# A change to a kernel

A Trainium2 kernel in raw Bass. Each change is traced through the code before it is run; then its result is given, and at the end why.

## The inputs

From the reference program:

~~~python
D_MODEL = 1024
BATCH = 1
SEQ = 512
DEPTH = 1
CHUNK = 64
Q_BLOCK = 128
HEAD_DIM = 64
H_DIFF = 4
H_FOX = 6
H_CHUNK = 6
N_PREV_CHUNKS = 8
REL_CLIP = 128
D_FF = 2816
CONV_WIDTH = 3
PLE_DIM = 256
EPS = 1e-6
NEG_INF = -1e30
W_DIFF = H_DIFF * HEAD_DIM
W_FOX = H_FOX * HEAD_DIM
W_CHUNK = H_CHUNK * HEAD_DIM
MIX_WIDTH = W_DIFF + W_FOX + W_CHUNK
IN_SIZES = (W_DIFF,) * 5 + (W_FOX,) * 3 + (H_FOX,) + (W_CHUNK,) * 3
IN_COLS = sum(IN_SIZES)
IN_SPLITS = tuple(int(c) for c in np.cumsum(IN_SIZES)[:-1])
ALIBI_SLOPES = tuple(2.0 ** (-8.0 * (h + 1) / H_DIFF) for h in range(H_DIFF))
SSD_EXPAND = 2
D_SSD = SSD_EXPAND * D_MODEL
SSD_HEADDIM = 64
SSD_HEADS = D_SSD // SSD_HEADDIM
SSD_GROUPS = 8
SSD_STATE = 128
SSD_CONV = 4
SSD_CHUNK = 128
D_XBC = D_SSD + 2 * SSD_GROUPS * SSD_STATE
POOL_WINDOWS = (2, 4, 8, 16)
POOL_GROUPS = len(POOL_WINDOWS)
D_POOL = D_MODEL
POOL_GDIM = D_POOL // POOL_GROUPS
N_BRANCHES = 2
N_EXPERTS = 64
TOP_K = 8
N_EXPERT_GROUPS = 8
def setup_inputs(seed=0):
    out = dict(first_inputs(seed))
    for name, value in second_inputs(seed + 1).items():
        if name != "x":
            out[name + "_2"] = value
    return out
def setup_inputs(seed=0):
    import zlib
    import numpy as np
    out = dict(_drawn_inputs(seed))
    spreads = {}
    factors = {'rel_bias': 3.892,
     'ln_ple': 3.96,
     'norm_mix_g_2': 6.093,
     'conv_b_2': 48.312,
     'D_skip_2': 64.0,
     'ssd_norm_g_2': 51.416,
     'pool_scale_2': 20.559,
     'final_norm_g_2': 7.783,
     'conv_b': 3.03,
     'norm_ffn_g_2': 8.0,
     'router_bias_2': 8.0}
    for name, (base, spread) in spreads.items():
        noise = np.random.default_rng([zlib.crc32(name.encode()), seed]).standard_normal(out[name].shape)
        drawn = base * np.exp(spread * noise) if base else spread * noise
        out[name] = __import__('jax').numpy.asarray(drawn.astype(out[name].dtype))
    for name, factor in factors.items():
        out[name] = (out[name] * factor).astype(out[name].dtype)
    return out
~~~

## The kernel

This version passes the check below. Parts that the changes do not touch are left out, as marked.

~~~python
import math
from contextlib import ExitStack
import concourse.bass as bass
from concourse import mybir
P = 128
T = 512
D = 1024
KD = D // P
TT = T // P
HD = 64
N_DIFF, N_FOX, N_CHUNK = 4, 6, 6
HEADS = N_DIFF + N_FOX + N_CHUNK
FF = 2816
FT = FF // P
# ... lines 15 to 21 left out
E = 64
EG = 8
FE = 256
# ... lines 25 to 34 left out
SHAPE_SIZES = [("ident", P), ("ones_d", P), ("ones_g", P), ("ones_h", P), ("tri", P), ("ones", P),
# ... lines 36 to 38 left out
def places(sizes):
    at, found = 0, {}
    for name, n in sizes:
        found[name] = (at, n)
        at += n
    return found, at
COLS, N_COLS = places(COLUMN_SIZES)
SHAPES, N_SHAPES = places(SHAPE_SIZES)
NSLOT = 3
# ... lines 48 to 50 left out
TOP = 8
HALF_ROWS = P // 2
MAX_HALVES = 2 * P // 2
MAX_BLOCKS = MAX_HALVES // 2
PAD_ROW = T
Y_ROWS = T + P
def two_blocks(nc, A, out_T, u_rows, y_rows):
# ... lines 58 to 63 left out
    with ctx:
# ... lines 65 to 67 left out
        def S(name):
            if name not in sems:
                sems[name] = ctx.enter_context(nc.semaphore(name))
            return sems[name]
        cols = sb("cols", [P, N_COLS])
        shp_at = -(-nc.sbuf_base // 32) * 32
        shp = sb("shp", [P, N_SHAPES])
# ... lines 75 to 85 left out
        banks = [ctx.enter_context(nc.psum_tensor(f"bank{i}", [P, 512], f32)) for i in range(8)]
# ... lines 87 to 105 left out
        def const(name):
            a, n = SHAPES[name]
            return shp[:, a:a + n]
        ident, ones, tri = const("ident"), const("ones"), const("tri")
# ... lines 110 to 169 left out
        moe = lay(0, gu=(4, 2 * KD * FE), dn=(4, 2 * D))
        moe.update(lay(4 * KD * FE, ut=(TT, D), choice=(TT, TOP, E), prod=(TT, TOP, E)))
        assert moe["end"] == 8 * KD * FE
        moe.update(lay(8 * KD * FE + 4 * D, OHb=(2, TOP, 2 * MAX_BLOCKS), OHs=(2, TOP, P)))
        assert moe["end"] == 8 * KD * FE + 8 * D
        moe.update(lay(moe["end"], sgu=(KD, 512), sdn=(2, D)))
        assert moe["end"] <= late["end"]
        moe.update(lay(moe["end"], ssg=(2, FE), sup=(2, FE), shid=(2, FE), shT=(2, 2 * P), sc=(TT, E), ch=(TT, E), mk=(TT, E),
                       left=(TT, E), sel=(TT, E), start=(TT, E), best=(TT, E), gone=(TT, 4, EG), nb=(E,), bend=(E,),
                       gsum=(TT, EG), gtop=(TT, EG), gf=(TT, EG), gm=(TT, EG), gneg=(TT, EG), top=(TT, TOP), ef=(TT, TOP),
                       wk=(TT, TOP), wsum=(TT,), place=(TT * TOP,), blk=(TT, TOP), spot=(TT, TOP), val=(TT, TOP),
                       hidT=(2, 2 * P), wcol=(2,), idx=(MAX_BLOCKS,), ws=(MAX_BLOCKS,), out=(MAX_BLOCKS,),
                       shift=(2,), loads=(2 * MAX_BLOCKS,)))
        moe["X"] = hn[:, 0:4, :].rearrange("p (a b) n -> p a (b n)", a=2)
        moe["xT"] = hn[:, 4:8, :].rearrange("p (a b) n -> p a (b n)", a=2)
        moe["y"] = moe["sy"] = sq.rearrange("p (a b) n -> p a (b n)", a=2)
        moe["sg"] = inv[:, 0, :].rearrange("p (a f) -> p a f", f=FE)
# ... lines 187 to 205 stand in the diff
        def ints(name, n, dt):
            return ctx.enter_context(nc.sbuf_tensor(name, [P, n], dt))
        gix = ints("gix", TT * 8, u32)
        eix = ints("eix", TT * TOP, u32)
        place_i, slot_i = ints("place_i", TT * TOP, i32), ints("slot_i", TT * TOP, i32)
        block_i = ints("block_i", TT * TOP, i32)
        rows_in = [ints(f"rows_in{i}", 1, u32) for i in range(2)]
        rows_out = [ints(f"rows_out{i}", 1, u32) for i in range(2)]
        rows_load = [ints(f"rows_load{i}", 2, u32) for i in range(2)]
        NORMS = {"n1": 0, "n2": 1, "n3": 2, "n4": 3, "n5": 4, "n6": 5}
        NORM_OUT = {"n1": 0, "n2": 1, "n3": 2, "n5": 3, "n6": 4}
        N_QK = 20
        PRODUCTS, _ = places([("z", N_QK + 5 * TT + 1), ("wo", KD), ("up", 2 * FT), ("down", 12), ("ple", 2 * KD),
                              ("x", 9), ("pool", KD), ("ssd", 6 * SG), ("gates", 16), ("ssd_out", 4),
                              ("pool_out", KD), ("wo2", KD), ("router", 1)])
# ... lines 221 to 228 stand in the diff
        HALF = PANEL // 2
        SLOT_AT = [s * PANEL for s in range(NSLOT)] + [s * HALF for s in range(4)]
        def slot(i, w):
            v = arena[:, SLOT_AT[SLOT_OF[i]]:SLOT_AT[SLOT_OF[i]] + KD * w]
            return v.rearrange("p (k n) -> p k n", n=w)
        def rows(W, k0, k1, c0, c1):
            return W[k0 * P:k1 * P, c0:c1].rearrange("(k p) n -> p k n", p=P)
        def add_panel(copies, semaphore, value, chosen=None, after=None):
# ... lines 237 to 242 left out
            PANELS.append(([(slot(i, w)[:, 0:b - a, d0:d0 + c1 - c0], rows(W, a, b, c0, c1))
                            for W, a, b, c0, c1, w, d0 in copies], semaphore, value))
# ... lines 245 to 247 left out
        Z_PANELS = [(0, 256), (256, 512), (512, 768), (768, 1024), (1024, 1280), (1280, 1536), (1536, 1792),
# ... lines 249 to 272 left out
        for half in range(2):
# ... lines 274 to 287 left out
        for half in range(2):
# ... lines 289 to 295 left out
        for half in range(2):
# ... lines 297 to 320 left out
        last = {s: [i for i in IN2 if SLOT_OF[i] == NSLOT + s][-1] for s in range(4)}
        FREED = {0: [last[0], last[1]], 1: [last[2], last[3]], 2: [IN2[-1]]}
        br_panel = len(PANELS)
        for half in range(2):
# ... lines 325 to 329 left out
        for half in range(2):
            add_panel(one(A["w_br_pool"], 0, KD, 512 * half, 512 * half + 512), S("product"), PRODUCTS["pool_out"] + 4 * half + 4)
        wo2_panel = len(PANELS)
        for half in range(2):
            add_panel(one(A["w_out_2"], 0, KD, 512 * half, 512 * half + 512), S("product"), PRODUCTS["wo2"] + 4 * half + 4)
        router_panel = add_panel(one(A["w_router"], 0, KD, 0, E), S("product"), PRODUCTS["router"] + 1)
        ARRIVED, counted = [], [0] * len(SLOT_AT)
        for i, (copies, _, _) in enumerate(PANELS):
            counted[SLOT_OF[i]] += 16 * len(copies)
            ARRIVED.append(counted[SLOT_OF[i]])
        W_UNITS, _ = places([("z", len(Z_PANELS)), ("wo", 4), ("up", FT), ("down", 12), ("ple", 4), ("in2", len(IN2_UNITS)),
                             ("pool_out", 4), ("wo2", 4)])
        W_UNITS = {name: first for name, (first, _) in W_UNITS.items()}
        W_LOW, _ = places([("z", len(Z_PANELS)), ("wo", 4), ("up", FT), ("down", 12), ("ple", 4), ("in2", len(IN2_TILES)),
                           ("pool_out", 4), ("wo2", 4)])
        W_LOW = {name: first for name, (first, _) in W_LOW.items()}
        def in2_part(u, of):
            n, width, _ = IN2_UNITS[u]
# ... lines 348 to 392 left out
        UNITS, MAPS = [], []
        for hh in range(HEADS):
            for qt in range(TT):
                first = len(MAPS)
# ... lines 397 to 404 left out
        def table(hh, qt):
            if hh < N_DIFF:
                whole = att["tab_diff"][:, hh, :]
            elif hh < N_DIFF + N_FOX:
                whole = const("causal")
# ... lines 410 to 414 left out
        def _(sp):
            for i, (copies, _, _) in enumerate(PANELS):
                for j in BEFORE[i]:
                    if j >= 0:
                        sp.wait_ge(PANELS[j][1], PANELS[j][2])
                for dst, src in copies:
                    sp.dma_start(dst, src).then_inc(S(f"panel_in_slot{SLOT_OF[i]}"), 16)
            sp.wait_ge(S("mixed"), 3 * KD)
# ... lines 423 to 449 stand in the diff
                for n in range(2):
                    sp.dma_start(acc[n][:, tt, :], y_rows[n * Y_ROWS + tt * P:n * Y_ROWS + (tt + 1) * P, :])\
                      .then_inc(S(f"panel_in_slot{tt}"), 16)
            for k in range(KD):
                sp.wait_ge(S("norm_out"), KD * NORM_OUT["n6"] + k + 1)
                sp.dma_start(out_T[k * P:(k + 1) * P, :], hn[:, k, :]).then_inc(S("stored"), 16)
            sp.wait_ge(S("stored"), 16 * KD)
        @block.gpsimd
        def _(pool_eng):
            pool_eng.dma_start(cols[:, :], A["cols"]).then_inc(S("cols_in"), 16)
            for k in range(4):
                pool_eng.dma_start(h[:, 2 * k:2 * k + 2, :],
                                   A["x_T"][2 * k * P:(2 * k + 2) * P, :].rearrange("(k p) n -> p k n", p=P))\
                        .then_inc(S(f"x_in{k}"), 16)
                if k == 0:
                    pool_eng.dma_start(shp[:, :], A["shape_consts"]).then_inc(S("shp_in"), 16)
# ... lines 466 to 471 left out
            for f in range(N_CHUNK):
                pool_eng.dma_start(att["tab_chunk"][:, f, :], A["rel_rows"][f]).then_inc(S("rel_in"), 16)
# ... lines 474 to 490 left out
            pool_eng.dma_start(ple["pT"], A["p_T"].rearrange("(k p) n -> p k n", p=P)).then_inc(S("p_in"), 16)
# ... lines 492 to 520 left out
            def gather(b, p):
                pool_eng.tensor_copy(rows_in[p][:, :], moe["idx"][:, bass.ds(b, 1)]).then_inc(S("rows_known"), 1)
                pool_eng.wait_ge(S("rows_known"), b + 1)
                pool_eng.nop(nofuse=True)
                pool_eng.indirect_dma_start(moe["X"][:, p, :], None, u_rows[0:T, :], bass.IndirectOffsetOnAxis(rows_in[p][:, :], 0),
                                            bounds_check=T - 1, oob_is_err=False).then_inc(S(f"x_gathered{p}"), 16)
            def scatter(b, p, added):
                pool_eng.tensor_copy(rows_out[p][:, :], moe["out"][:, bass.ds(b, 1)]).then_inc(S("rows_back"), 1)
                pool_eng.wait_ge(S("rows_back"), b + 1)
                pool_eng.wait_ge(S("y_copied"), b * 2 + (2 * TT + 2))
                pool_eng.wait_ge(S(f"y_added{1 - p}"), added * 16)
                pool_eng.nop(nofuse=True)
                pool_eng.indirect_dma_start(y_rows, bass.IndirectOffsetOnAxis(rows_out[p][:, :], 0), moe["y"][:, p, :], None,
# ... lines 534 to 581 stand in the diff
            scatter(pairs_but_one * 2, 0, pairs)
            scatter(pairs_but_one * 2 + 1, 1, pairs + 1)
        @block.tensor
        def _(pe):
            def product(out, w, rhs, nk, first=True, last=True):
                for k in range(nk):
                    ins = nc.tensor.matmul(out, w(k), rhs(k), start=first and k == 0, stop=last and k == nk - 1)
                return ins
            def split_product(out, w_high, w_low, x_high, x_low, ready=None):
                for k in range(KD):
                    if ready is not None:
                        ready(k)
                    for n, (w, x) in enumerate(((w_high(k), x_high(k)), (w_high(k), x_low(k)), (w_low(k), x_high(k)))):
# ... lines 595 to 608 left out
            def staged_product(t, tile, x_high, x_low, first, order=lambda k: k):
                if t == 0:
                    for n in range(2):
                        out, w_high, w_low = tile(n)
                        high_pass(out, w_high, w_low, x_high,
                                  (lambda k: pe.wait_ge(S("x_high"), first + order(k) + 1)) if n == 0 else None)
                out, w_high, w_low = tile(t)
                if t < 2:
                    return low_pass(out, w_high, x_low,
                                    (lambda k: pe.wait_ge(S("x_low"), first + order(k) + 1)) if t == 0 else None)
# ... lines 619 to 667 left out
            def scores(u):
                hh, qt, first, n = UNITS[u]
                r = HD * (hh % 2)
                W = P * (qt + 1)
# ... lines 672 to 684 left out
            def transposes(u):
                hh, qt, first, n = UNITS[u]
# ... lines 687 to 802 left out
            ins.then_inc(S("pe_made"), 1)
# ... lines 804 to 929 left out
            def score_transposes():
# ... lines 931 to 934 left out
                ins.then_inc(S("pe_made"), 1)
            def row_transposes(tt):
                for half in range(2):
# ... lines 938 to 940 left out
                    for q in range(4):
                        ins = nc.tensor.transpose(bank[:, q * P:(q + 1) * P], hn[:, 4 * half + q, tt * P:(tt + 1) * P],
                                                  ident)
# ... lines 944 to 949 left out
            def shared_transposes(tt):
                pe.wait_ge(S("sh_hid"), tt + 1)
                if tt == 0:
                    pe.wait_ge(S("act_made"), ACT_MADE["sc_done"])
                if tt >= 1:
                    pe.wait_ge(S("sh_hT"), tt)
# ... lines 956 to 961 stand in the diff
            def shared_down(tt):
                pe.wait_ge(S("sh_hT"), tt + 1)
                for half in range(2):
                    if tt >= 2:
                        pe.wait_ge(S("y_copied"), 2 * (tt - 2) + half + 1)
                    else:
                        pe.wait_ge(S("ut_done"), 2 * TT)
# ... lines 969 to 975 stand in the diff
                pe.wait_ge(S("selected"), 1)
                sel = moe["sel"].rearrange("p t e -> p (t e)")
                nc.tensor.matmul(banks[3][:, 0:TT * E], const("before"), sel, start=True, stop=False)
                for back in range(1, TT):
                    nc.tensor.matmul(banks[3][:, back * E:TT * E], ones, sel[:, 0:(TT - back) * E], start=False,
                                     stop=back == TT - 1)
                for tt in range(TT):
# ... lines 983 to 1003 stand in the diff
                    ins = nc.tensor.matmul(banks[3][:, 0:2 * MAX_BLOCKS], moe["OHs"][:, tt % 2, k, :],
                                           moe["OHb"][:, tt % 2, k, :], start=tt == 0 and k == 0,
                                           stop=tt == TT - 1 and k == TOP - 1)
# ... lines 1007 to 1013 left out
            shared_up(1)
            counts()
# ... lines 1016 to 1025 stand in the diff
            for tt in range(TT):
                table(tt)
            shared_transposes(3)
            shared_down(3)
            pe.wait_ge(S("sh_hT"), TT)
            def block_transposes(b, p, gathers):
                pe.wait_ge(S(f"x_gathered{p}"), gathers * 16)
                for half in range(2):
                    for q in range(4):
                        c = (4 * half + q) * P
                        ins = nc.tensor.transpose(banks[half][:, q * P:(q + 1) * P], moe["X"][:, p, c:c + P], ident)
                    ins.then_inc(S("moe_tr"), 1)
            def rows_of(ap, lane):
# ... lines 1039 to 1051 stand in the diff
                        gate_up = moe["gu"][:, 2 * p + c, :].rearrange("p (t k n) -> p t k n", t=2, n=FE)
                        ins = nc.tensor.matmul(rows_of(out, c), columns_of(moe["xT"][:, p, :], k, c), gate_up[:, :, k, :],
                                               start=k == 0, stop=k == KD - 1)
                ins.then_inc(S("up_through"), 1)
            def hidden_transposes(b, p):
                pe.wait_ge(S("moe_hid"), b + 1)
                for f in range(2):
                    ins = nc.tensor.transpose(banks[4][:, f * P:(f + 1) * P],
                                              moe["hid"][:, p, :].rearrange("p (r f) -> p f r", f=2)[:, f, :], ident)
                ins.then_inc(S("moe_ht"), 1)
            def block_down(b, p, loads):
                pe.wait_ge(S("hT_done"), b + 1)
                pe.wait_ge(S(f"down_in{p}"), loads * 32)
                for half in range(2):
                    pe.wait_ge(S("y_copied"), b * 2 + (2 * TT + half - 1))
                    for k in range(2):
                        for c in range(2):
                            at = k * D + 512 * half
                            ins = nc.tensor.matmul(rows_of(banks[5 + half], c), columns_of(moe["hidT"][:, p, :], k, c),
# ... lines 1071 to 1092 stand in the diff
            pe.wait_ge(S("acc_added"), TT)
            for d in range(KD):
                if d >= 7:
                    pe.wait_ge(S("h_done"), 4 * KD + d - 6)
                for tt in range(TT):
                    ins = nc.tensor.transpose(banks[d % 7][:, tt * P:(tt + 1) * P], acc[0][:, tt, d * P:(d + 1) * P], ident)
# ... lines 1099 to 1101 left out
        def _(act):
# ... lines 1103 to 1112 left out
            def shifted(name, first):
                for k in range(KD):
                    act.wait_ge(S("norm_mul"), KD * (NORMS[name] - NORMS["n4"]) + k + 1)
                    nc.scalar.activation(hn[:, k, :], hn[:, k, :], ACT.Identity,
                                         bias=mod[:, first + k:first + k + 1]).then_inc(S("norm_out"), 1)
# ... lines 1118 to 1175 left out
            def exponentials(u):
                hh, qt, first, n = UNITS[u]
# ... lines 1178 to 1182 left out
            def transposed(u):
                hh, qt, _, _ = UNITS[u]
# ... lines 1185 to 1202 left out
            def high_weights(name, u, *free):
                if u % 2 == 0:
                    panel_here(act, {"wo": wo_panel, "ple": gate_panel, "pool_out": bp_panel, "wo2": wo2_panel}[name] + u // 2)
                if free:
                    act.wait_ge(*free)
# ... lines 1208 to 1320 left out
            act.wait_ge(S("pe_made"), PE_MADE["tok_ready"])
# ... lines 1322 to 1423 left out
            nc.scalar.activation(SCORES_T, banks[0][0:E, :], ACT.Sigmoid).then_inc(S("act_made"), 1)
            def row_tiles(tt):
# ... lines 1426 to 1432 left out
                act.dma_start(u_rows[tt * P:(tt + 1) * P, :], moe["ut"][:, tt, :]).then_inc(S("u_stored"), 16)
# ... lines 1434 to 1472 left out
            def block_rows(b, p):
                for half in range(2):
                    act.wait_ge(S("moe_tr"), b * 2 + (half + 1))
                    nc.scalar.activation(moe["xT"][:, p, 512 * half:512 * half + 512], banks[half][:, :], ACT.Copy)\
                      .then_inc(S("xT_done"), 1)
            def block_gate(b, p):
# ... lines 1479 to 1485 stand in the diff
            block_rows(1, 1)
            block_gate(0, 0)
            with act.Fori(1, pairs) as i:
# ... lines 1489 to 1491 left out
            block_gate(pairs_but_one * 2 + 1, 1)
            squares("n6", lambda k: (S("h_done"), 4 * KD + k + 1))
        @block.vector
        def _(dve):
            steps = 0
            def counted_step(ins):
                nonlocal steps
                steps += 1
                ins.then_inc(S("vector_step"), 1)
            def steps_done():
                dve.wait_ge(S("vector_step"), steps)
            def step(ins):
                counted_step(ins)
                steps_done()
# ... lines 1506 to 1512 left out
            def low_parts(high, first):
                for k in range(KD):
                    dve.wait_ge(S("x_high"), first + k + 1)
# ... lines 1516 to 1562 left out
            def logits(u):
                hh, qt, first, n = UNITS[u]
                W = P * (qt + 1)
# ... lines 1566 to 1575 left out
            def probabilities(u):
                hh, qt, m, n = UNITS[u]
                W = P * (qt + 1)
# ... lines 1579 to 1630 left out
            for i in range(2 * FT):
# ... lines 1632 to 1635 left out
                for back in (1, 2):
# ... lines 1637 to 1639 left out
                    dve.wait_ge(S("taps"), 2 * i + back)
# ... lines 1641 to 1698 left out
            for i in range(KD):
# ... lines 1700 to 1703 left out
                cur, back, a = x, 1, 0
                while back < w:
# ... lines 1706 to 1708 left out
                    cur, back, a = nxt, 2 * back, 1 - a
# ... lines 1710 to 1845 left out
            iota = const("iota")
            groups = lambda ap: ap.rearrange("p t (g e) -> p (t g) e", e=E // EG)
            over = lambda ap: ap.rearrange("p t g -> p (t g)").unsqueeze(2).to_broadcast([P, TT * EG, E // EG])
            flat = lambda ap: ap.rearrange("p t e -> p (t e)")
            ch, mk, best, gsum, gm, gneg = (moe[name] for name in ("ch", "mk", "best", "gsum", "gm", "gneg"))
            counted_step(nc.vector.tensor_scalar(moe["shift"][:, 0:1], const("row"), float(HALF_ROWS), float(Y_ROWS), ALU.is_ge,
                                                 ALU.mult))
# ... lines 1853 to 1861 stand in the diff
              .then_inc(S("ch_done"), 1)
            dve.wait_ge(S("ch_done"), 1)
            for tt in range(TT):
                for g in range(EG):
                    counted_step(nc.vector.max(best[:, tt, 8 * g:8 * g + 8], ch[:, tt, 8 * g:8 * g + 8]))
            steps_done()
            step(nc.vector.tensor_tensor(flat(gsum), groups(best)[:, :, 0], groups(best)[:, :, 1], ALU.add))
            for tt in range(TT):
                counted_step(nc.vector.max(moe["gtop"][:, tt, :], gsum[:, tt, :]))
            steps_done()
            for tt in range(TT):
                counted_step(nc.vector.max_index(gix[:, tt * EG:(tt + 1) * EG], moe["gtop"][:, tt, :], gsum[:, tt, :]))
            steps_done()
            step(nc.vector.tensor_copy(flat(moe["gf"]), gix[:, :]))
            step(nc.vector.tensor_tensor(moe["gone"], moe["gf"][:, :, 0:4].unsqueeze(3).to_broadcast([P, TT, 4, EG]),
                                         iota[:, 0:EG].unsqueeze(1).unsqueeze(1).to_broadcast([P, TT, 4, EG]),
# ... lines 1878 to 1907 left out
            dve.wait_ge(S("pe_made"), PE_MADE["counted"])
# ... lines 1909 to 1913 left out
            step(nc.vector.tensor_tensor(pcol("bstart"), moe["bend"], moe["nb"], ALU.subtract))
            step(nc.vector.scalar_tensor_tensor(moe["start"], pcol("bstart").unsqueeze(1).to_broadcast([P, TT, E]),
                                                float(HALF_ROWS), banks[3][:, 0:TT * E].rearrange("p (t e) -> p t e", e=E),
                                                ALU.mult, ALU.add))
            step(nc.vector.tensor_scalar(pcol("pairs"), moe["bend"][:, E - 1:E], -1.0, None, ALU.add))
            step(nc.vector.tensor_copy(place_i[:, 0:1], pcol("pairs")))
            step(nc.vector.tensor_scalar(block_i[:, 0:1], place_i[:, 0:1], 2, None, ALU.arith_shift_right))
            step(nc.vector.tensor_copy(pcol("pairs"), block_i[:, 0:1]))
            step(nc.vector.tensor_scalar(pcol("fourth"), pcol("pairs"), 1.0, None, ALU.add))
            step(nc.vector.scalar_tensor_tensor(pcol("half"), pcol("lane"), pcol("fourth"), pcol("pos"), ALU.mult, ALU.add))
            step(nc.vector.tensor_scalar(pcol("back"), pcol("half"), -1.0, None, ALU.add))
            for name, at in (("expert", "half"), ("last", "back")):
                step(nc.vector.tensor_scalar(pcol("junk"), moe["bend"], pcol(at), None, ALU.is_le, ALU.add,
                                             accum_out=pcol(name)))
            for name in ("expert", "last"):
                step(nc.vector.tensor_scalar(pcol(name), pcol(name), float(E - 1), None, ALU.min))
            counted_step(nc.vector.tensor_tensor(pcol("new"), pcol("expert"), pcol("last"), ALU.not_equal))
# ... lines 1931 to 1947 stand in the diff
            counted_step(nc.vector.tensor_copy(pcol("at"), block_i[:, :]))
            counted_step(nc.vector.tensor_copy(flat(moe["spot"]), slot_i[:, :]))
            step(nc.vector.tensor_scalar(pcol("minus"), pcol("fourth"), -2.0, None, ALU.mult))
            for j in range(1, 4):
                step(nc.vector.tensor_scalar(pcol("fourths"), pcol("fourth"), float(j), None, ALU.mult))
                step(nc.vector.tensor_scalar(pcol(f"in{j}"), pcol("at"), pcol("fourths"), None, ALU.is_ge))
            blk, spot, in1, in2 = flat(moe["blk"]), flat(moe["spot"]), pcol("in1"), pcol("in2")
            step(nc.vector.tensor_tensor(in1, in1, pcol("in3"), ALU.add))
            step(nc.vector.tensor_tensor(blk, in1, in2, ALU.add))
            step(nc.vector.scalar_tensor_tensor(blk, blk, pcol("minus"), in2, ALU.mult, ALU.add))
            step(nc.vector.scalar_tensor_tensor(blk, pcol("at"), 2.0, blk, ALU.mult, ALU.add))
            step(nc.vector.tensor_tensor(in1, in1, in2, ALU.subtract))
            step(nc.vector.scalar_tensor_tensor(spot, in1, float(HALF_ROWS), spot, ALU.mult, ALU.add))
            step(nc.vector.scalar_tensor_tensor(moe["val"], moe["spot"], -1.0,
# ... lines 1962 to 1975 stand in the diff
                by_block = lambda ap: ap[:, tt, :].unsqueeze(2).to_broadcast([P, TOP, MAX_BLOCKS])
                tokens_part, weights_part = (moe["OHb"][:, tt % 2, :, j * MAX_BLOCKS:(j + 1) * MAX_BLOCKS] for j in range(2))
                counted_step(nc.vector.tensor_tensor(moe["OHs"][:, tt % 2, :, :],
                                                     moe["spot"][:, tt, :].unsqueeze(2).to_broadcast([P, TOP, P]),
                                                     iota.unsqueeze(1).to_broadcast([P, TOP, P]), ALU.is_equal))
                step(nc.vector.tensor_tensor(tokens_part, by_block(moe["blk"]),
                                             iota[:, 0:MAX_BLOCKS].unsqueeze(1).to_broadcast([P, TOP, MAX_BLOCKS]),
                                             ALU.is_equal))
# ... lines 1984 to 1987 left out
            nc.vector.tensor_copy(moe["ws"], banks[3][:, MAX_BLOCKS:2 * MAX_BLOCKS]).then_inc(S("blocks_known"), 1)
            nc.vector.tensor_scalar(moe["idx"], banks[3][:, 0:MAX_BLOCKS], const("pad_row"), None, ALU.add)\
              .then_inc(S("blocks_known"), 1)
            dve.wait_ge(S("blocks_known"), 2)
            nc.vector.tensor_scalar(moe["out"], moe["idx"], moe["shift"][:, 0:1], None, ALU.add)\
              .then_inc(S("blocks_known"), 1)
            def block_hidden(b, p):
                dve.wait_ge(S("moe_sg"), b + 1)
                nc.vector.tensor_tensor(moe["hid"][:, p, :], moe["sg"][:, p, :], banks[2 + p][:, FE:2 * FE], ALU.mult)\
# ... lines 1997 to 2000 left out
            def block_out(b, p, added):
                dve.wait_ge(S("w_known"), b + 1)
                dve.wait_ge(S(f"y_added{p}"), added * 16)
                for half in range(2):
                    dve.wait_ge(S(("moe_y", "down_through")[half]), b + (1 + 2 * half))
                    nc.vector.tensor_scalar(moe["y"][:, p, 512 * half:512 * half + 512], banks[5 + half][:, :],
                                            moe["wcol"][:, p:p + 1], None, ALU.mult).then_inc(S("y_copied"), 1)
            steps_done()
# ... lines 2009 to 2015 stand in the diff
            with dve.Fori(1, pairs) as i:
                for b, p in ((i * 2 + (-1), 1), (i * 2, 0)):
                    block_hidden_T(b + (-1), 1 - p)
                    block_hidden(b, p)
                    block_out(b + (-1), 1 - p, i)
            block_hidden_T(pairs_but_one * 2, 0)
            block_hidden(pairs_but_one * 2 + 1, 1)
            block_out(pairs_but_one * 2, 0, pairs)
            block_hidden_T(pairs_but_one * 2 + 1, 1)
            block_out(pairs_but_one * 2 + 1, 1, pairs)
            for tt in range(TT):
                dve.wait_ge(S(f"panel_in_slot{tt}"), counted[tt] + 32)
# ... lines 2028 to 2034 left out
def shape_constants(np):
    p = np.arange(P)[:, None]
    j = np.arange(P)[None, :]
    key = np.arange(T)[None, :] - (T - P)
    parts = {
# ... lines 2040 to 2052 left out
        "iota": np.tile(j * 1.0, (P, 1)),
# ... lines 2054 to 2058 left out
def kernel(**inputs):
# ... lines 2060 to 2101 left out
    feed, A = {}, {}
    for name, a in arrays.items():
        feed[f"in_{name}"] = np.ascontiguousarray(a)
        A[name] = nc.dram_tensor(f"in_{name}", a.shape, mybir.dt.from_np(a.dtype), kind="ExternalInput").ap()
# ... lines 2106 to 2111 left out
~~~

## The check

Each version is built for the chip and then run in the instruction-level simulator with its race detector on. The run must end, and the outputs must be finite and agree with the reference within bounds. A version can fail by a data race, a semaphore race, a deadlock, NaN or inf, wrong values, a read of memory that it has not written, or a refusal by the build. The simulator fills memory that was never written with NaN and refuses most reads of bytes that still belong to an earlier tile.

## Change 1, to the kernel above

~~~diff
--- before.py
+++ after.py
@@ -187,19 +187,14 @@
         moe["hid"] = inv[:, 1, :].rearrange("p (a f) -> p a f", f=FE)
         moe["zero"] = moe["prod"].rearrange("p t k e -> p (t k e)")[:, 0:D]
         inv_flat = inv.rearrange("p a n -> p (a n)")
-        PLAN_COLS, _ = places([(name, 1) for name in ("lane", "pos", "free", "pairs", "minus", "half", "back", "expert", "last",
-                                                      "new", "first", "needed", "key", "fourth", "fourths", "runs",
-                                                      "rows")] +
-                              [("bstart", E), ("junk", E), ("order", P), ("in1", TT * TOP), ("in2", TT * TOP),
+        PLAN_COLS, _ = places([(name, 1) for name in ("lane", "pos", "pairs", "minus", "half", "back", "expert", "last", "new",
+                                                      "first", "fourth", "fourths", "rows")] +
+                              [("bstart", E), ("junk", E), ("in1", TT * TOP), ("in2", TT * TOP),
                                ("in3", TT * TOP), ("at", TT * TOP)])
         def pcol(name):
             at, width = PLAN_COLS[name]
             return inv_flat[:, at:at + width]
-        PLAN_ROWS, plan_rows = places([("expert", P), ("lane", P), ("free", P), ("needed", MAX_BLOCKS), ("runs", 1),
-                                       ("pairs", 1)])
-        PLAN = {name: first for name, (first, _) in PLAN_ROWS.items()}
-        assert PLAN["pairs"] < 512
-        plan = shp[:, SHAPES["dist"][0]:SHAPES["dist"][0] + plan_rows].bitcast(mybir.dt.int32)
+        plan = shp[:, SHAPES["dist"][0]:SHAPES["dist"][0] + 1].bitcast(mybir.dt.int32)
         SCORES_T = sq[0:E, 0, :]
         acc = [lay(n * TT * D, acc=(TT, D))["acc"] for n in range(2)]
         u32, i32 = mybir.dt.uint32, mybir.dt.int32
@@ -221,8 +216,7 @@
         PRODUCTS = {name: first for name, (first, _) in PRODUCTS.items()}
         ACT_MADE = {name: n + 1 for n, name in enumerate(("lam_exp", "fg_ln", "c_act", "expA", "dt_ln", "dtp_done",
                                                           "tok_done", "scores", "sc_done"))}
-        PE_MADE = {name: n + 1 for n, name in enumerate(("tok_ready", "sc_ready", "counted", "runs_counted",
-                                                         "loads_made", "plan_in_rows"))}
+        PE_MADE = {name: n + 1 for n, name in enumerate(("tok_ready", "sc_ready", "counted", "runs_counted"))}
         PREPARED = {"halved": 0, "lam_dot": 1, "subln": 3, "neg_lam": 4, "tables": 5}
         PANELS = []
         SLOT_OF, BEFORE, latest = [], [], [-1] * NSLOT
@@ -423,27 +417,9 @@
             sp.dma_start(moe["sgu"][:, :, 0:FE], A["ws_gate"].rearrange("(k p) n -> p k n", p=P)).then_inc(S("shared_in"), 16)
             sp.dma_start(moe["sgu"][:, :, FE:2 * FE], A["ws_up"].rearrange("(k p) n -> p k n", p=P)).then_inc(S("shared_in"), 16)
             sp.dma_start(moe["sdn"], A["ws_down"].rearrange("(k p) n -> p k n", p=P)).then_inc(S("shared_in"), 16)
-            def load_run(m, first=False):
-                e = sp.value_load(plan[0:1, bass.ds(m + PLAN["expert"], 1)], min_val=0, max_val=E - 1)
-                lane = sp.value_load(plan[0:1, bass.ds(m + PLAN["lane"], 1)], min_val=0, max_val=3)
-                free = sp.value_load(plan[0:1, bass.ds(m + PLAN["free"], 1)], min_val=1, max_val=MAX_BLOCKS)
-                for name, dst in (("we_gate", moe["gu"][:, :, 0:KD * FE]), ("we_up", moe["gu"][:, :, KD * FE:2 * KD * FE])):
-                    if not first:
-                        sp.wait_ge(S(f"{name}_in"), m * 16)
-                    sp.wait_ge(S("up_through"), free)
-                    sp.nop(nofuse=True)
-                    sp.dma_start(dst[:, bass.ds(lane, 1), :].rearrange("p a f -> p (a f)"),
-                                 A[name][bass.ds(e, 1)].rearrange("a (p k) n -> p (a k n)", k=KD))\
-                      .then_inc(S(f"{name}_in"), 16)
-            sp.wait_ge(S("u_stored"), 16 * TT)
-            sp.wait_ge(S("plan_known"), 1)
-            runs = sp.value_load(plan[0:1, PLAN["runs"]:PLAN["runs"] + 1], min_val=2, max_val=MAX_HALVES)
-            pairs_but_one = sp.value_load(plan[0:1, PLAN["pairs"]:PLAN["pairs"] + 1], min_val=TT * TOP // 2 - 1,
-                                            max_val=MAX_BLOCKS // 2 - 1)
+            sp.wait_ge(S("blocks_known"), 3)
+            pairs_but_one = sp.value_load(plan[0:1, 0:1], min_val=TT * TOP // 2 - 1, max_val=MAX_BLOCKS // 2 - 1)
             pairs = pairs_but_one + 1
-            load_run(0, True)
-            with sp.Fori(1, runs) as m:
-                load_run(m)
             for p in range(2):
                 sp.wait_ge(S(f"y_added{p}"), pairs * 16 + 16)
             for tt in range(TT):
@@ -534,48 +510,62 @@
                                             compute_op=ALU.add).then_inc(S(f"y_added{p}"), 16)
             def weights(b, p):
                 pool_eng.tensor_copy(moe["wcol"][:, p:p + 1], moe["ws"][:, bass.ds(b, 1)]).then_inc(S("w_known"), 1)
-            down_rows = A["we_down"].rearrange("a (p k) n -> (a p) (k n)", k=2)
-            def down_loads(b, p):
+            expert_rows = {name: A[name].rearrange("a (p k) n -> (a p) (k n)", k=k)
+                           for name, k in (("we_gate", KD), ("we_up", KD), ("we_down", 2))}
+            def expert_load(name, dst, p, c, semaphore):
+                pool_eng.indirect_dma_start(dst, None, expert_rows[name], bass.IndirectOffsetOnAxis(rows_load[p][:, c:c + 1], 0),
+                                            bounds_check=E * P - 1, oob_is_err=False).then_inc(S(f"{semaphore}{p}"), 16)
+            def gate_up_loads(b, p):
                 pool_eng.tensor_copy(rows_load[p][:, :], moe["loads"][:, bass.ds(b * 2, 2)]).then_inc(S("load_rows"), 1)
                 pool_eng.wait_ge(S("load_rows"), b + 1)
+                pool_eng.wait_ge(S("up_through"), b + 1)
+                pool_eng.nop(nofuse=True)
+                for c in range(2):
+                    gate_up = moe["gu"][:, 2 * p + c, :].rearrange("p (t n) -> p t n", t=2)
+                    expert_load("we_gate", gate_up[:, 0, :], p, c, "gate_up_in")
+                    expert_load("we_up", gate_up[:, 1, :], p, c, "gate_up_in")
+            def down_loads(b, p):
                 pool_eng.wait_ge(S("down_through"), b + 1)
                 pool_eng.nop(nofuse=True)
                 for c in range(2):
-                    pool_eng.indirect_dma_start(moe["dn"][:, 2 * p + c, :], None, down_rows,
-                                                bass.IndirectOffsetOnAxis(rows_load[p][:, c:c + 1], 0),
-                                                bounds_check=E * P - 1, oob_is_err=False).then_inc(S(f"down_in{p}"), 16)
+                    expert_load("we_down", moe["dn"][:, 2 * p + c, :], p, c, "down_in")
+            pool_eng.wait_ge(S("u_stored"), 16 * TT)
             pool_eng.wait_ge(S("loads_known"), 1)
+            gate_up_loads(0, 0)
             down_loads(0, 0)
             pool_eng.wait_ge(S("blocks_known"), 3)
-            pairs_but_one = pool_eng.value_load(plan[0:1, PLAN["pairs"]:PLAN["pairs"] + 1], min_val=TT * TOP // 2 - 1,
-                                                max_val=MAX_BLOCKS // 2 - 1)
+            pairs_but_one = pool_eng.value_load(plan[0:1, 0:1], min_val=TT * TOP // 2 - 1, max_val=MAX_BLOCKS // 2 - 1)
             pairs = pairs_but_one + 1
-            pool_eng.wait_ge(S("u_stored"), 16 * TT)
             pool_eng.wait_ge(S("sh_gu"), TT)
             for p in range(2):
                 gather(p, p)
                 weights(p, p)
+            gate_up_loads(1, 1)
             down_loads(1, 1)
             for p in range(2):
                 pool_eng.wait_ge(S("moe_tr"), 2 * p + 2)
                 gather(2 + p, p)
+            gate_up_loads(2, 0)
             for p in range(2):
                 pool_eng.wait_ge(S(f"shared_stored{p}"), 16 * TT // 2)
             pool_eng.wait_ge(S("second_zeroed"), 16 * (TT + 1))
-            down_loads(2, 0)
-            scatter(0, 0, 1)
-            weights(2, 0)
             with pool_eng.Fori(2, pairs) as i:
                 pool_eng.wait_ge(S("moe_tr"), i * 4 + (-2))
                 gather(i * 2, 0)
+                gate_up_loads(i * 2 + (-1), 1)
+                down_loads(i * 2 + (-2), 0)
+                scatter(i * 2 + (-4), 0, i + (-1))
+                weights(i * 2 + (-2), 0)
+                pool_eng.wait_ge(S("moe_tr"), i * 4)
+                gather(i * 2 + 1, 1)
+                gate_up_loads(i * 2, 0)
                 down_loads(i * 2 + (-1), 1)
                 scatter(i * 2 + (-3), 1, i)
                 weights(i * 2 + (-1), 1)
-                pool_eng.wait_ge(S("moe_tr"), i * 4)
-                gather(i * 2 + 1, 1)
-                down_loads(i * 2, 0)
-                scatter(i * 2 + (-2), 0, i)
-                weights(i * 2, 0)
+            gate_up_loads(pairs_but_one * 2 + 1, 1)
+            down_loads(pairs_but_one * 2, 0)
+            scatter(pairs_but_one * 2 + (-2), 0, pairs_but_one)
+            weights(pairs_but_one * 2, 0)
             down_loads(pairs_but_one * 2 + 1, 1)
             scatter(pairs_but_one * 2 + (-1), 1, pairs)
             weights(pairs_but_one * 2 + 1, 1)
@@ -956,6 +946,8 @@
                 for f in range(2):
                     ins = nc.tensor.transpose(banks[2][:, f * P:(f + 1) * P],
                                               moe["shid"][:, tt % 2, f * P:(f + 1) * P], ident)
+                    if tt == 2 and f == 0:
+                        ins.then_inc(S("up_through"), 1)
                     if tt == TT - 1 and f == 0:
                         ins.then_inc(S("up_through"), 1)
                 ins.then_inc(S("sh_ht"), 1)
@@ -969,7 +961,7 @@
                     for k in range(2):
                         ins = nc.tensor.matmul(banks[4 + (2 * tt + half) % 4][:, :], moe["shT"][:, tt % 2, k * P:(k + 1) * P],
                                                moe["sdn"][:, k, 512 * half:512 * half + 512], start=k == 0, stop=k == 1)
-                        if tt == TT - 1 and half == k == 0:
+                        if tt >= TT - 2 and half == k == 0:
                             ins.then_inc(S("down_through"), 1)
                     ins.then_inc(S("sh_y"), 1)
             def counts():
@@ -983,21 +975,10 @@
                     ins = nc.tensor.matmul(banks[3][:, TT * E:(TT + 1) * E], ones, moe["sel"][:, tt, :], start=tt == 0,
                                            stop=tt == TT - 1)
                 ins.then_inc(S("pe_made"), 1)
-            def run_counts():
-                pe.wait_ge(S("new_runs"), 1)
-                nc.tensor.matmul(banks[3][:, 0:1], tri, pcol("new"), start=True, stop=True).then_inc(S("pe_made"), 1)
-            def plan_in_rows():
-                pe.wait_ge(S("plan_made"), 2)
-                nc.tensor.matmul(banks[0][:, 0:P], pcol("rows").to_broadcast([P, P]), ident, start=True, stop=True)\
+            def load_rows():
+                pe.wait_ge(S("plan_made"), 1)
+                nc.tensor.matmul(banks[3][:, 0:P], pcol("rows").to_broadcast([P, P]), ident, start=True, stop=True)\
                   .then_inc(S("pe_made"), 1)
-                for j, name in enumerate(("expert", "lane", "free")):
-                    ins = nc.tensor.matmul(banks[3][0:1, j * P:(j + 1) * P], pcol(name), pcol("order"), start=True, stop=True)
-                ins.then_inc(S("down_through"), 1)
-                nc.tensor.matmul(banks[3][0:1, PLAN["needed"]:PLAN["runs"]], pcol("needed"),
-                                 ident.rearrange("p (i c) -> p i c", c=2)[:, :, 1], start=True, stop=True)\
-                  .then_inc(S("up_through"), 1)
-                nc.tensor.matmul(banks[3][0:1, PLAN["runs"]:PLAN["pairs"]], pcol("new"), ones[:, 0:1], start=True,
-                                 stop=True).then_inc(S("pe_made"), 1)
             def table(tt):
                 pe.wait_ge(S("table_ready"), tt + 1)
                 for k in range(TOP):
@@ -1016,10 +997,9 @@
             shared_transposes(0)
             shared_down(0)
             shared_up(2)
-            run_counts()
+            load_rows()
             shared_transposes(1)
             shared_down(1)
-            plan_in_rows()
             shared_up(3)
             shared_transposes(2)
             shared_down(2)
@@ -1039,13 +1019,9 @@
                 return ap[HALF_ROWS * lane:HALF_ROWS * (lane + 1)]
             def columns_of(ap, k, lane):
                 return ap[:, k * P + HALF_ROWS * lane:k * P + HALF_ROWS * (lane + 1)]
-            def loads_needed(b):
-                return pe.value_load(plan[0:1, bass.ds(b + PLAN["needed"], 1)], min_val=32, max_val=16 * MAX_HALVES)
-            def block_up(b, p):
-                needed = loads_needed(b)
+            def block_up(b, p, loads):
                 pe.wait_ge(S("xT_done"), b * 2 + 2)
-                for name in ("we_gate", "we_up"):
-                    pe.wait_ge(S(f"{name}_in"), needed)
+                pe.wait_ge(S(f"gate_up_in{p}"), loads * 64)
                 out = banks[2 + p].rearrange("p (t n) -> p t n", n=FE)
                 for k in range(KD):
                     for c in range(2):
@@ -1071,22 +1047,22 @@
                                                    moe["dn"][:, 2 * p + c, at:at + 512], start=k == 0, stop=k == 1)
                     ins.then_inc(S(("moe_y", "down_through")[half]), 1)
             pe.wait_ge(S("blocks_known"), 3)
-            pairs_but_one = pe.value_load(plan[0:1, PLAN["pairs"]:PLAN["pairs"] + 1], min_val=TT * TOP // 2 - 1,
+            pairs_but_one = pe.value_load(plan[0:1, 0:1], min_val=TT * TOP // 2 - 1,
                                             max_val=MAX_BLOCKS // 2 - 1)
             pairs = pairs_but_one + 1
             block_transposes(0, 0, 1)
             pe.wait_ge(S("xT_done"), 2)
             block_transposes(1, 1, 1)
-            block_up(0, 0)
+            block_up(0, 0, 1)
             with pe.Fori(1, pairs) as i:
-                for b, p in ((i * 2 + (-1), 1), (i * 2, 0)):
+                for b, p, loads in ((i * 2 + (-1), 1, i), (i * 2, 0, i + 1)):
                     hidden_transposes(b + (-1), 1 - p)
                     pe.wait_ge(S("xT_done"), b * 2 + 2)
                     block_transposes(b + 1, 1 - p, i + 1)
-                    block_up(b, p)
+                    block_up(b, p, loads)
                     block_down(b + (-1), 1 - p, i)
             hidden_transposes(pairs_but_one * 2, 0)
-            block_up(pairs_but_one * 2 + 1, 1)
+            block_up(pairs_but_one * 2 + 1, 1, pairs)
             block_down(pairs_but_one * 2, 0, pairs)
             hidden_transposes(pairs_but_one * 2 + 1, 1)
             block_down(pairs_but_one * 2 + 1, 1, pairs)
@@ -1479,7 +1455,7 @@
                 act.wait_ge(S("up_through"), b + 3)
                 nc.scalar.activation(moe["sg"][:, p, :], banks[2 + p][:, 0:FE], ACT.Silu).then_inc(S("moe_sg"), 1)
             act.wait_ge(S("blocks_known"), 3)
-            pairs_but_one = act.value_load(plan[0:1, PLAN["pairs"]:PLAN["pairs"] + 1], min_val=TT * TOP // 2 - 1,
+            pairs_but_one = act.value_load(plan[0:1, 0:1], min_val=TT * TOP // 2 - 1,
                                             max_val=MAX_BLOCKS // 2 - 1)
             pairs = pairs_but_one + 1
             block_rows(0, 0)
@@ -1853,9 +1829,8 @@
             step(nc.vector.tensor_copy(place_i[:, 0:1], const("row")))
             counted_step(nc.vector.tensor_scalar(slot_i[:, 0:1], place_i[:, 0:1], 3, None, ALU.bitwise_and))
             counted_step(nc.vector.tensor_scalar(slot_i[:, 1:2], place_i[:, 0:1], 2, None, ALU.arith_shift_right))
-            step(nc.vector.tensor_scalar(slot_i[:, 2:3], place_i[:, 0:1], 1, None, ALU.arith_shift_right))
-            step(nc.vector.tensor_copy(inv_flat[:, PLAN_COLS["lane"][0]:PLAN_COLS["lane"][0] + 3], slot_i[:, 0:3]))
-            step(nc.vector.tensor_scalar(pcol("free"), pcol("free"), 1.0, None, ALU.add))
+            steps_done()
+            step(nc.vector.tensor_copy(inv_flat[:, PLAN_COLS["lane"][0]:PLAN_COLS["lane"][0] + 2], slot_i[:, 0:2]))
             dve.wait_ge(S("pe_made"), PE_MADE["sc_ready"])
             nc.vector.tensor_tensor(ch, banks[2][:, 0:TT * E].rearrange("p (t e) -> p t e", e=E),
                                     col("router_bias", 0, E).unsqueeze(1).to_broadcast([P, TT, E]), ALU.add)\
@@ -1931,17 +1906,15 @@
             step(nc.vector.tensor_scalar(pcol("first"), pcol("pos"), 0.0, None, ALU.is_equal))
             step(nc.vector.tensor_tensor(pcol("new"), pcol("new"), pcol("first"), ALU.max))
             step(nc.vector.tensor_tensor(pcol("first"), pcol("pos"), pcol("fourth"), ALU.is_lt))
-            nc.vector.tensor_tensor(pcol("new"), pcol("new"), pcol("first"), ALU.mult).then_inc(S("new_runs"), 1)
+            step(nc.vector.tensor_tensor(pcol("new"), pcol("new"), pcol("first"), ALU.mult))
+            step(nc.vector.tensor_scalar(pcol("rows"), pcol("expert"), float(P), -float(E * P), ALU.mult, ALU.add))
+            step(nc.vector.tensor_tensor(pcol("rows"), pcol("rows"), pcol("new"), ALU.mult))
+            nc.vector.tensor_scalar(pcol("rows"), pcol("rows"), float(E * P), None, ALU.add).then_inc(S("plan_made"), 1)
             step(nc.vector.tensor_tensor(prod, choice, moe["start"].unsqueeze(2).to_broadcast([P, TT, TOP, E]), ALU.mult))
             step(nc.vector.tensor_reduce(moe["place"].rearrange("p (t k) -> p t k", k=TOP), prod, AX.X, ALU.add))
             dve.wait_ge(S("pe_made"), PE_MADE["runs_counted"])
-            step(nc.vector.tensor_copy(pcol("runs"), banks[3][:, 0:1]))
-            counted_step(nc.vector.tensor_scalar(pcol("needed"), pcol("runs"), 16.0, None, ALU.mult))
-            step(nc.vector.tensor_scalar(pcol("key"), pcol("runs"), pcol("new"), -1.0, ALU.mult, ALU.add))
-            nc.vector.tensor_scalar(pcol("order"), iota, pcol("key"), None, ALU.is_equal).then_inc(S("plan_made"), 1)
-            step(nc.vector.tensor_scalar(pcol("rows"), pcol("expert"), float(P), -float(E * P), ALU.mult, ALU.add))
-            step(nc.vector.tensor_tensor(pcol("rows"), pcol("rows"), pcol("new"), ALU.mult))
-            nc.vector.tensor_scalar(pcol("rows"), pcol("rows"), float(E * P), None, ALU.add).then_inc(S("plan_made"), 1)
+            nc.vector.tensor_scalar(moe["loads"], banks[3][:, 0:P], const("row"), None, ALU.add)\
+              .then_inc(S("loads_known"), 1)
             step(nc.vector.tensor_copy(place_i[:, :], moe["place"]))
             step(nc.vector.tensor_scalar(slot_i[:, :], place_i[:, :], HALF_ROWS - 1, None, ALU.bitwise_and))
             step(nc.vector.tensor_scalar(block_i[:, :], place_i[:, :], 6, None, ALU.arith_shift_right))
@@ -1962,14 +1935,7 @@
                                                 const("tokens").unsqueeze(2).to_broadcast([P, TT, TOP]), ALU.mult,
                                                 ALU.add))
             step(nc.vector.tensor_scalar(flat(moe["val"]), flat(moe["val"]), -float(PAD_ROW), None, ALU.add))
-            dve.wait_ge(S("pe_made"), PE_MADE["loads_made"])
-            nc.vector.tensor_scalar(moe["loads"], banks[0][:, 0:P], const("row"), None, ALU.add)\
-              .then_inc(S("loads_known"), 1)
-            dve.wait_ge(S("pe_made"), PE_MADE["plan_in_rows"])
-            counted_step(nc.vector.tensor_copy(plan[0:1, PLAN["pairs"]:PLAN["pairs"] + 1], pcol("pairs")[0:1, :]))
-            steps_done()
-            nc.vector.tensor_copy(plan[0:1, 0:PLAN["pairs"]], banks[3][0:1, 0:PLAN["pairs"]]).then_inc(S("plan_known"), 1)
-            dve.wait_ge(S("plan_known"), 1)
+            counted_step(nc.vector.tensor_copy(plan[0:1, 0:1], pcol("pairs")[0:1, :]))
             for tt in range(TT):
                 if tt >= 2:
                     dve.wait_ge(S("table_part"), tt - 1)
@@ -2009,7 +1975,7 @@
             for p in range(2):
                 dve.wait_ge(S(f"shared_stored{p}"), 16 * TT // 2)
             dve.wait_ge(S("blocks_known"), 3)
-            pairs_but_one = dve.value_load(plan[0:1, PLAN["pairs"]:PLAN["pairs"] + 1], min_val=TT * TOP // 2 - 1,
+            pairs_but_one = dve.value_load(plan[0:1, 0:1], min_val=TT * TOP // 2 - 1,
                                             max_val=MAX_BLOCKS // 2 - 1)
             pairs = pairs_but_one + 1
             block_hidden(0, 0)
~~~

### Trace

1. The diff, hunk by hunk.
- Plan columns shrink to 13 single columns plus the wide ones; `plan` becomes one int32 column of `dist`.
- `PE_MADE` loses two names.
- SP loses `load_run` and keeps one `value_load`.
- Pool gains `gate_up_loads` (`gu`, `rows_load`, `gate_up_in0/1`) and a reordered loop.
- PE: `up_through` is raised at `tt == 2` and `tt == 3`; `down_through` at `tt >= 2`; `load_rows` writes bank 3; `block_up` waits `loads * 64`.
- ACT and DVE read `plan[0:1, 0:1]`; DVE makes `rows` earlier and reads `loads` from bank 3.

2. Plan columns. `"lane","pos"` are adjacent, and the copy is now 2 wide from `slot_i[:, 0:2]`, with `steps_done()` before it. `free`, `needed`, `key`, `order` and `runs` have no printed reader left. `rows` is written under that name before PE reads it.

3. The PE semaphore baselines. ACT still waits `up_through >= b + 3`, so two increments must precede block 0. Removed: one in `plan_in_rows`. Added: one at `tt == 2, f == 0`. The total is 2 again, and block k's end gives k+3. `down_through` loses one in `plan_in_rows` and gains `tt == 2`; with `tt == 3` that is 2, which `block_out`'s `b + 3` needs. In each loop the other increment (`sh_ht`, `sh_y`) lands on a different instruction.

4. `load_rows`. It waits `plan_made >= 1`, raised by the last `rows` write, each earlier write being a `step`. The matmul gives out[m, n] = rows[n] into bank 3 columns 0:128, then `pe_made` = 4 = `runs_counted`. Is bank 3 still being read for `start`? Those DVE reads are `step`s ahead of `plan_made`, so they are finished.

5. Can `table(0)` overwrite bank 3 before `loads` has been read? The read carries only `loads_known`, which DVE does not wait on, and `dve.wait_ge(S("plan_known"), 1)` went away. PE waits `table_ready >= 1`, raised by later DVE work (the raising line is left out). The Trainium skill's VectorE page says the next operation does not start until the pipe empties unless it overlaps under the held rules, and its PSUM page calls that queue strict FIFO. Several `step` waits also lie between the two, each on a later DVE instruction's completion. A later DVE completion therefore follows this read; the residual doubt is how strictly the detector models it.

6. The index values. Column j of `rows` belongs to lane j & 3, position j >> 2. Block b, half p = b % 2, lane 2p+c, position b // 2 gives column 2b + c, which is `moe["loads"][:, bass.ds(b * 2, 2)]`. A new expert gives 128e + partition; a repeated one gives 8192 + partition, above `E * P - 1`, hence skipped and the old lane contents remain. `expert_rows` with k = 8 makes rows of 8*256 = 2048 elements, matching `gate_up[:, 0, :]` and the layout `block_up` reads as (t k n).

7. Who owns the bytes of `gu`? A lane is 4096 columns. Lanes 0 and 1 cover 0 to 8192; lanes 2 and 3 cover 8192 to 16384, shared with `ut`, `choice`, `prod` and `zero`. Load 0 waits `u_stored`, `loads_known` and `up_through >= 1`, now after `shared_transposes(2)`, later on PE than the old increment. Load 1 waits `up_through >= 2`, after the tables and `shared_transposes(3)`, plus `blocks_known >= 3` and `u_stored`. The old `free` for runs 2 and 3 was also 2, so the `zero` copies in left-out lines are not less protected. `dn` lanes 2 and 3 over `OHb` and `OHs` need `down_through >= 2`, raised in `shared_down(3)`, which follows all tables.

8. The count of `gate_up_in{p}`. Each load has 2 lanes times 2 copies times 16 = 64. `block_up(0, 0, 1)` waits 64; at i = 1, b = 1 waits 64 on p = 1, b = 2 waits 128 on p = 0; the last, b = 2*pairs - 1, waits pairs*64. Can a later load fill an earlier wait? Load b waits `up_through >= b + 1`, meaning block b-2 on the same lanes is finished, so its wait has already passed. The DMA page's warning about shared counts is met by that order.

9. `rows_load[p]` reuse. Load b fills it, `down_loads(b, p)` reads it. The order is gate 0, down 0, gate 1, down 1, gate 2, then i = 2: gate 3, down 2, gate 4, down 3. Is index set 2 overwritten before down 2 uses it? gate 4 stands after down 2 on the Pool queue. Completion of down 2's DMA is not waited for there, but the previous Pool order likewise rewrote this buffer before `block_down` had consumed the preceding DMA, so the offsets must be taken when the DMA is issued. The Trainium skill says the Q7 cores generate these descriptors, which fits. `load_rows` counts b+1 in order 0, 1, 2, and so on to 2*pairs - 1.

10. Loop order, with scatter arguments. i = 2 scatters blocks 0 and 1 with added 1 and 2; i = 3 blocks 2 and 3 with 2 and 3. The last trip, i = pairs-1, reaches 2*pairs-5; the tail does 2*pairs-4 with pairs-1, 2*pairs-3 with pairs, then the unchanged two. Every `added` equals the other parity's earlier scatters plus the initial 16. Weights run 0, 1, then 2i-2, 2i-1, then the last two; each follows the scatter of the block two before, so `wcol[p]` is free. Gathers remain 2i and 2i+1.

11. Does the new order deadlock? Trip i: `moe_tr >= 4i-2` needs transposes of 2i-2, whose loads are issued. gate 2i-1 needs block_up(2i-3), load already issued. down 2i-2 needs block_down(2i-4), issued one trip before. scatter 2i-4 needs block_out(2i-4), which needs scatter 2i-6. `moe_tr >= 4i` needs transposes of 2i-1, gathered last trip. gate 2i needs block_up(2i-2), loaded last trip. down 2i-1 needs block_down(2i-3), and scatter 2i-3 needs block_out(2i-3) with weights 2i-3 known. At i = 2, gate 3 needs `up_through >= 4`, block_up(1), load 1. The tail's gate 2*pairs-1 needs block_up(2*pairs-3). No cycle. In the prologue, gate 0 and down 0 wait on shared rows that need no later printed Pool instruction.

12. The one-column plan. `counted_step(... plan[0:1, 0:1] ...)` is followed by `step`s in the table loop before `blocks_known` reaches 3, and all engines, SP now included, wait for 3 before `value_load`. SP's final loads into `acc` (0 to 8192) still wait both `y_added` totals, after the last use of lanes 0 and 1.

13. Weighing. No certain fault was met. The riskiest access is the `loads` read of bank 3 against `table(0)`, closed by `pe.wait_ge(S("table_ready"), tt + 1)` with DVE's ordered execution; next is the `rows_load` rewrite. The forecast is that the run ends with values within bounds.

Verdict before the run: it passes the check (chance of passing: 81 in 100).

### Result

The version failed with a data race.

~~~text
RaceCondition: Single-core race (core 0)
WRITE(rows_load0) without proper synchronization with prior op READ(rows_load0) that updates gate_up_in0 to 96, but this WRITE only waited on gate_up_in0 >= 64.
Prior Instruction I-773 :  PL DMACopy out=[dt.float32@arena_set+2048:[[37928, 128], [1, 2048]]] in=[dt.float32@in_we_up_set:[[2048, 8192], [1, 2048]], dt.uint32@rows_load0_set:[[2, 128], [1, 1]], R[Pool_val_8191_771]] queue=qPoolDynamic mode=Copy oob_is_err=False cce_op=AluOpType.bypass single_packet=False ant_dge_precooked=False  update:S[gate_up_in0]+=16
Current Instruction I-891 :  PL TensorCopy out=[dt.uint32@rows_load0_set:[[2, 128], [1, 2]]] in=[dt.float32@arena_set:R[Pool_tmp_898][[37928, 128], [1, 2]]]  update:S[load_rows]++1
~~~

## Why change 1 failed

Another version passed the same check. Against the failing version (the hunks that bear on the fault; 2 others are left out):

~~~diff
--- before.py
+++ after.py
@@ -206,6 +206,7 @@
         block_i = ints("block_i", TT * TOP, i32)
         rows_in = [ints(f"rows_in{i}", 1, u32) for i in range(2)]
         rows_out = [ints(f"rows_out{i}", 1, u32) for i in range(2)]
+        rows_down = [ints(f"rows_down{i}", 2, u32) for i in range(2)]
         rows_load = [ints(f"rows_load{i}", 2, u32) for i in range(2)]
         NORMS = {"n1": 0, "n2": 1, "n3": 2, "n4": 3, "n5": 4, "n6": 5}
         NORM_OUT = {"n1": 0, "n2": 1, "n3": 2, "n5": 3, "n6": 4}
@@ -512,23 +513,27 @@
                 pool_eng.tensor_copy(moe["wcol"][:, p:p + 1], moe["ws"][:, bass.ds(b, 1)]).then_inc(S("w_known"), 1)
             expert_rows = {name: A[name].rearrange("a (p k) n -> (a p) (k n)", k=k)
                            for name, k in (("we_gate", KD), ("we_up", KD), ("we_down", 2))}
-            def expert_load(name, dst, p, c, semaphore):
-                pool_eng.indirect_dma_start(dst, None, expert_rows[name], bass.IndirectOffsetOnAxis(rows_load[p][:, c:c + 1], 0),
+            def expert_load(name, dst, rows, p, c, semaphore):
+                pool_eng.indirect_dma_start(dst, None, expert_rows[name], bass.IndirectOffsetOnAxis(rows[:, c:c + 1], 0),
                                             bounds_check=E * P - 1, oob_is_err=False).then_inc(S(f"{semaphore}{p}"), 16)
             def gate_up_loads(b, p):
+                pool_eng.wait_ge(S("up_through"), b + 1)
+                pool_eng.nop(nofuse=True)
                 pool_eng.tensor_copy(rows_load[p][:, :], moe["loads"][:, bass.ds(b * 2, 2)]).then_inc(S("load_rows"), 1)
                 pool_eng.wait_ge(S("load_rows"), b + 1)
-                pool_eng.wait_ge(S("up_through"), b + 1)
                 pool_eng.nop(nofuse=True)
                 for c in range(2):
                     gate_up = moe["gu"][:, 2 * p + c, :].rearrange("p (t n) -> p t n", t=2)
-                    expert_load("we_gate", gate_up[:, 0, :], p, c, "gate_up_in")
-                    expert_load("we_up", gate_up[:, 1, :], p, c, "gate_up_in")
+                    expert_load("we_gate", gate_up[:, 0, :], rows_load[p], p, c, "gate_up_in")
+                    expert_load("we_up", gate_up[:, 1, :], rows_load[p], p, c, "gate_up_in")
             def down_loads(b, p):
                 pool_eng.wait_ge(S("down_through"), b + 1)
                 pool_eng.nop(nofuse=True)
+                pool_eng.tensor_copy(rows_down[p][:, :], moe["loads"][:, bass.ds(b * 2, 2)]).then_inc(S("down_rows"), 1)
+                pool_eng.wait_ge(S("down_rows"), b + 1)
+                pool_eng.nop(nofuse=True)
                 for c in range(2):
-                    expert_load("we_down", moe["dn"][:, 2 * p + c, :], p, c, "down_in")
+                    expert_load("we_down", moe["dn"][:, 2 * p + c, :], rows_down[p], p, c, "down_in")
             pool_eng.wait_ge(S("u_stored"), 16 * TT)
             pool_eng.wait_ge(S("loads_known"), 1)
             gate_up_loads(0, 0)
~~~

The message says that `pool_eng.tensor_copy(rows_load[p][:, :], ...)` rewrites offsets that an earlier indirect DMA is not known to have finished reading.

Each even-numbered `gate_up_loads` adds 64 to `gate_up_in0`: load 0 ends at 64, and load 2 runs 80, 96, 112, 128. So 96 is lane 0's `we_up` copy of `gate_up_loads(2, 0)`, which fits `arena_set+2048`. I-891 has a register offset, so it is the copy for block 4, at i = 2. Before it Pool has waited `moe_tr` >= 8. PE's `block_transposes(3, ...)` precedes `block_up(2, ...)`, so only block 0's wait for 64 is implied. The wait `up_through` >= 5, which implies `block_up(2)` and 128, stands after the copy.

The repair moves that wait before the copy. `down_loads(2, 0)` reads the same offsets, which that wait would not cover; `rows_down`, refilled after `down_through` >= b + 1, separates them. This is a cure. The rule comes from the message.

Chip harm is unclear: the Trainium skill says Q7 cores generate the descriptors, but not when offsets are last read.

The trace in hindsight. Step 9 asked the right question and closed it wrongly. It saw that down 2's completion was not awaited, then assumed "the offsets must be taken when the DMA is issued", because the previous order rewrote the buffer too. It did not ask what had ordered that rewrite, and it considered only the down DMA, not gate/up load 2.

The earlier order put `down_loads(i * 2 + (-1), 1)`, `scatter(i * 2 + (-3), 1, i)` before `down_loads(i * 2, 0)`. That scatter waits `y_added0` >= 16i, the completion of scatter 2i-4, issued on Pool's queue after down load 2i-2. This is likely what protected the rewrite. The new order places the copy for gate 4 before `scatter(i * 2 + (-3), 1, i)`, so the cover is gone. Step 8's order is right for `gu`, but its `up_through` wait stands below the offset copy.

Step 5 named a possible bank 3 overlap; the message does not report it, and the printed hunks of the passing version do not touch those lines.

To carry over. When indirect loads are added or reordered, treat the offset tile as read until the DMA's completion is known, and look for a wait before the copy that refills it. If an earlier order got away with the refill, find the wait that covered it.
